# A change to a kernel

A Trainium2 kernel in Tile. Each change is traced through the code before it is run; then its result is given, and at the end why.

## The inputs

From the reference program:

~~~python
D_MODEL = 1024
BATCH = 1
SEQ = 256
DEPTH = 1
HEAD_DIM = 64
N_HEADS_A = 8
DILATED_PATTERNS = ((128, 1), (512, 4), (2048, 16))
N_HEADS_B = 4
DIFF_V_DIM = 2 * HEAD_DIM
WIDTH_A = N_HEADS_A * HEAD_DIM
WIDTH_B = N_HEADS_B * DIFF_V_DIM
N_ALIBI_HEADS = N_HEADS_A + N_HEADS_B
ALIBI_IDX_A = (0, 1, 3, 4, 6, 7, 9, 10)
ALIBI_IDX_B = (2, 5, 8, 11)
IN_SIZES = (WIDTH_A, WIDTH_A, WIDTH_A,
            N_HEADS_B * 2 * HEAD_DIM, N_HEADS_B * 2 * HEAD_DIM, WIDTH_B,
            D_MODEL, D_MODEL)
IN_TOTAL = sum(IN_SIZES)
Q_BLOCK = 128
MASK_VALUE = -1e30
N_EXPERTS = 32
TOP_K = 4
D_EXPERT = D_MODEL
SWIGLU_ALPHA = 1.702
SWIGLU_LIMIT = 7.0
MOE_BLOCK = 256
LN_EPS = 1e-5
SUBLN_EPS = 1e-5
DEEPNORM_ALPHA = (2.0 * DEPTH) ** 0.25
DEEPNORM_BETA = (8.0 * DEPTH) ** -0.25
kernel_name = "hybrid_dilated_diffattn_moe_encoder"
_drawn_inputs = setup_inputs
def setup_inputs(seed: int = 0) -> dict:
    key = jax.random.key(seed)
    ks = jax.random.split(key, 24)
    f32 = jnp.float32
    def nrm(k, shape, scale):
        return jax.random.normal(k, shape, f32) * scale
    col_scale = np.ones((IN_TOTAL,), np.float32)
    offs = np.concatenate([[0], np.cumsum(IN_SIZES)])
    col_scale[offs[2]:offs[3]] = DEEPNORM_BETA
    col_scale[offs[5]:offs[6]] = DEEPNORM_BETA
    return {
        "x": jax.random.normal(ks[0], (BATCH, SEQ, D_MODEL), f32),
        "w_in": nrm(ks[1], (DEPTH, D_MODEL, IN_TOTAL), D_MODEL ** -0.5) * jnp.asarray(col_scale),
        "b_in": nrm(ks[2], (DEPTH, IN_TOTAL), 0.01),
        "lambda_q1": nrm(ks[3], (DEPTH, HEAD_DIM), 0.1),
        "lambda_k1": nrm(ks[4], (DEPTH, HEAD_DIM), 0.1),
        "lambda_q2": nrm(ks[5], (DEPTH, HEAD_DIM), 0.1),
        "lambda_k2": nrm(ks[6], (DEPTH, HEAD_DIM), 0.1),
        "subln_g": 1.0 + nrm(ks[7], (DEPTH, DIFF_V_DIM), 0.02),
        "w_proj_a": nrm(ks[8], (DEPTH, WIDTH_A, D_MODEL), WIDTH_A ** -0.5),
        "w_proj_b": nrm(ks[9], (DEPTH, WIDTH_B, D_MODEL), WIDTH_B ** -0.5),
        "w_out": nrm(ks[10], (DEPTH, D_MODEL, D_MODEL), D_MODEL ** -0.5 * DEEPNORM_BETA),
        "b_out": nrm(ks[11], (DEPTH, D_MODEL), 0.01),
        "ln1_g": 1.0 + nrm(ks[12], (DEPTH, D_MODEL), 0.02),
        "ln1_b": nrm(ks[13], (DEPTH, D_MODEL), 0.02),
        "w_router": nrm(ks[14], (DEPTH, D_MODEL, N_EXPERTS), D_MODEL ** -0.5),
        "b_router": nrm(ks[15], (DEPTH, N_EXPERTS), 0.01),
        "w_up": nrm(ks[16], (DEPTH, N_EXPERTS, D_MODEL, 2 * D_EXPERT), D_MODEL ** -0.5),
        "b_up": nrm(ks[17], (DEPTH, N_EXPERTS, 2 * D_EXPERT), 0.01),
        "w_down": nrm(ks[18], (DEPTH, N_EXPERTS, D_EXPERT, D_MODEL), D_EXPERT ** -0.5 * DEEPNORM_BETA),
        "b_down": nrm(ks[19], (DEPTH, N_EXPERTS, D_MODEL), 0.01),
        "ln2_g": 1.0 + nrm(ks[20], (DEPTH, D_MODEL), 0.02),
        "ln2_b": nrm(ks[21], (DEPTH, D_MODEL), 0.02),
    }
def setup_inputs(seed=0):
    import zlib
    import numpy as np
    out = dict(_drawn_inputs(seed))
    spreads = {}
    factors = {'lambda_q1': 4.454,
     'lambda_k1': 3.542,
     'lambda_q2': 41.794,
     'subln_g': 6.367,
     'b_out': 4.079,
     'b_router': 4.124,
     'b_up': 8.0,
     'b_down': 8.0,
     'ln2_g': 8.695,
     'ln2_b': 8.113}
    for name, (base, spread) in spreads.items():
        noise = np.random.default_rng([zlib.crc32(name.encode()), seed]).standard_normal(out[name].shape)
        drawn = base * np.exp(spread * noise) if base else spread * noise
        out[name] = __import__('jax').numpy.asarray(drawn.astype(out[name].dtype))
    for name, factor in factors.items():
        out[name] = (out[name] * factor).astype(out[name].dtype)
    return out
~~~

## The kernel

This version passes the check below. Parts that the changes do not touch are left out, as marked.

~~~python
import math
from contextlib import ExitStack
import numpy as np
import concourse.bass as bass
import concourse.tile as tile
from concourse import mybir
from concourse._compat import with_exitstack
F32 = mybir.dt.float32
F32R = mybir.dt.float32r
BF16 = mybir.dt.bfloat16
I32 = mybir.dt.int32
AF = mybir.ActivationFunctionType
ALU = mybir.AluOpType
PSUM = bass.MemoryType.PSUM
DRAM = bass.MemoryType.DRAM
P = 128
D = 1024
T = 256
NT = T // P
KD = D // P
NE = 32
TOPK = 4
CAP = 64
HD = 64
FE = 1024
ALPHA = 2.0 ** 0.25
LAM0 = 0.8 - 0.6 * math.exp(0.0)
EPS = 1e-5
LIMIT = 7.0
SWA = 1.702
BIG = 3.0e38
SLOPES = (2.0 ** (-8.0 * np.arange(1, 13) / 12.0)).astype(np.float32)
IDX_A = (0, 1, 3, 4, 6, 7, 9, 10)
IDX_B = (2, 5, 8, 11)
C_ID, C_TRI, C_IO, C_DIST, C_NLC = 0, 128, 256, 384, 896
C_SEL = 1408
C_ALL = 1440
def constants():
    c = np.zeros((P, C_ALL), np.float32)
    p = np.arange(P)
    c[:, C_ID:C_ID + P] = np.eye(P)
    c[:, C_TRI:C_TRI + P] = (p[:, None] < p[None, :])
    c[:, C_IO:C_IO + P] = (p % CAP + 1)[None, :]
    c[:, C_SEL:] = (p[:, None] % NE == np.arange(NE)[None, :])
    t = np.arange(T)
    d = np.abs(t[:, None] - t[None, :])
    n = (d <= 64).astype(int) + (d % 4 == 0) + (d % 16 == 0)
    nlc = np.where(n > 0, -np.log(np.maximum(n, 1)), 1e30)
    for tt in range(NT):
        c[:, C_DIST + tt * T:C_DIST + (tt + 1) * T] = d[tt * P:(tt + 1) * P]
        c[:, C_NLC + tt * T:C_NLC + (tt + 1) * T] = nlc[tt * P:(tt + 1) * P]
    return c
def bcast(ap, n, inner):
    return bass.AP(tensor=ap.tensor, offset=ap.offset, ap=[[0, n], [1, inner]])
@with_exitstack
def encoder(ctx, tc, x, xt, w_mix, b_in, lam, b_out, ln1b, cols, b_r, w_ex, b_up, b_dn,
            cst, out):
    nc = tc.nc
    V, S, G, PE = nc.vector, nc.scalar, nc.gpsimd, nc.tensor
    big = ctx.enter_context(tc.tile_pool(name="big", bufs=1))
    const = ctx.enter_context(tc.tile_pool(name="const", bufs=1))
    small = ctx.enter_context(tc.tile_pool(name="small", bufs=2))
    moe = ctx.enter_context(tc.tile_pool(name="moe", bufs=1))
    SLOTS = ("a0", "qa", "qb", "tab", "v", "pt", "p", "gbc", "oa", "ob", "ga", "bup", "gb", "s0", "s1", "s2", "w0", "w1",
             "x0", "x1")
    def slot(n, dt=F32):
        return big.tile([P, 2048], dt, name=f"r_{n}", tag=f"r_{n}")
    def part(t, lo, n, a):
        return t[:, lo:lo + n].rearrange("p (a b) -> p a b", a=a)
    ident = const.tile([P, P], F32, name="ident")
    io1 = const.tile([P, P], F32, name="io1")
    ones = const.tile([P, P], F32, name="ones")
    V.memset(ones, 1.0)
    epsc = const.tile([P, 1], F32, name="epsc")
    V.memset(epsc, EPS)
    sel = const.tile([P, NE], BF16, name="sel")
    bupp = const.tile([P, 2 * FE], BF16, name="bupp")
    x1 = const.tile([P, NT, D], F32, name="x1")
    posm = const.tile([P, NT, NE], F32, name="posm")
    gat = const.tile([P, NT, NE], F32, name="gat")
    gatT = const.tile([NE + 1, NT, P], F32, name="gatT")
    cnti = const.tile([P, NE + 1], I32, name="cnti")
    here = {}
    stream = [("g", 0), ("u", 0)]
    for e in range(NE):
        stream += [(("g", e + 1), ("d", e), ("u", e + 1)), (("d", e),)][e == NE - 1]
    stream = [(b, e, m) for b, e in stream for m in range(4)]
    def load():
        n = len(here)
        b, e, m = stream[n]
        r = slot(SLOTS[n % len(SLOTS)])
        here[b, e, m] = part(r, 0, 2048, 2)
        c = 1024 if n == len(stream) - 1 else 2048
        for i in range(0, 2048, c):
            nc.sync.dma_start(r[:, i:i + c], w_ex[e, 4 * "gud".index(b) + m, :, i:i + c])
    def weights(b, e):
        while (b, e, 3) not in here:
            load()
        return lambda k: here[b, e, k // 2][:, k % 2]
    with ExitStack() as c1:
        c1.enter_context(tc.manual_schedule())
        psm = c1.enter_context(tc.tile_pool(name="psm", bufs=4, space=PSUM))
        pss = c1.enter_context(tc.tile_pool(name="pss", bufs=1, space=PSUM))
        pst = c1.enter_context(tc.tile_pool(name="pst", bufs=2, space=PSUM))
        xraw = x1.rearrange("p a (c t) -> p (a c) t", t=T)
        xtv = xt.rearrange("(k p) t -> p k t", p=P)
        sl = [slot(n) for n in ("s0", "s1", "s2")]
        slabs = {}
        def load_slab(n, c=2048):
            slabs[n] = sl[n % 3]
            for i in range(0, 2048, c):
                nc.sync.dma_start(slabs[n][:, i:i + c], w_mix[n, :, i:i + c])
        slabs[0] = sl[0]
        for k in range(0, 4, 2):
            nc.sync.dma_start(xraw[:, k:k + 2], xtv[:, k:k + 2])
            nc.sync.dma_start(slabs[0][:, k * 512:(k + 2) * 512], w_mix[0, :, k * 512:(k + 2) * 512])
        nc.sync.dma_start(xraw[:, 4:], xtv[:, 4:])
        bcol = const.tile([P, 73], F32, name="bcol")
        S.dma_start(bcol, cols[:, 0:73])
        load_slab(1)
        v = part(slot("v"), 0, 2048, NT)
        tb = slot("tab")
        dist, nlc, vbc = (part(tb, a, b, NT) for a, b in ((0, 512), (512, 512), (1024, 1024)))
        nc.sync.dma_start(vbc[:, 0], bcast(b_in[1024:1536], P, 512))
        load_slab(2)
        xs2 = [part(slot(n, F32R), 0, 2048, 4) for n in ("x0", "x1")]
        xhl = [xs2[k // 4][:, k % 4] for k in range(KD)]
        nbq = const.tile([P, 41], F32, name="nbq")
        V.tensor_scalar(nbq, bcol[:, :41], -0.125, None, op0=ALU.mult)
        g08 = const.tile([P, 1], F32, name="g08")
        V.tensor_scalar(g08, bcol[:, 40:41], 1.0 - LAM0, None, op0=ALU.mult)
        ws = [slot("w0", F32R), slot("w1", F32R)]
        pieces_in = {}
        def split(n):
            m, i = n // 4, n % 4
            src = slabs[m][:, i * 512:(i + 1) * 512]
            w = ws[n // 2 % 2][:, n % 2 * 1024:n % 2 * 1024 + 1024]
            h, l = w[:, :512], w[:, 512:]
            if m in (2, 3, 8, 9):
                S.activation(h, src, AF.Copy, scale=-0.125)
                V.scalar_tensor_tensor(l, src, -0.125, h.bitcast(F32), op0=ALU.mult, op1=ALU.subtract)
            else:
                S.copy(h, src)
                (G if i == 3 and m or i == 1 and 0 < m < 18 else V).tensor_sub(l, src, h.bitcast(F32))
            pieces_in[n] = w
            if i == 3 and m + 3 < 28:
                load_slab(m + 3)
        hooks = {}
        def at(n, f, *a):
            hooks.setdefault(n, []).append((f, a))
        def next_piece(n):
            for f, a in hooks.pop(n - 1, ()):
                f(*a)
            if n + 3 < 28 * 4:
                split(n + 3)
            return pieces_in.pop(n)
        def products_f(os, n):
            for i in range(4):
                w = next_piece(n + i)
                for j in range(2):
                    for a in range(2):
                        x2 = xhl[2 * i + a]
                        h, l = (w[:, b + a * 256 + j * P:b + a * 256 + (j + 1) * P] for b in (0, 512))
                        if i == 3 and a == 1:
                            PE.matmul(os[j][:, :T], l, x2[:, :T], start=False, stop=False)
                            PE.matmul(os[j], h, x2, start=False, stop=True)
                        else:
                            PE.matmul(os[j], h, x2, start=i == 0 and a == 0, stop=False)
                            PE.matmul(os[j][:, :T], l, x2[:, :T], start=False, stop=False)
        def products_t(os, n, data, ks, last):
            for i, k in enumerate(ks):
                w = next_piece(n + i)
                for tt in range(NT):
                    h, l = data(k, tt)
                    PE.matmul(os[tt], h, w[:, :512], start=k == 0, stop=False)
                    PE.matmul(os[tt], h, w[:, 512:], start=False, stop=False)
                    PE.matmul(os[tt], l, w[:, :512], start=False, stop=k == last)
        def products_q(o, w, i, tt):
            for a in range(2):
                k = 2 * i + a
                (h, l), wh, wl = merged(k, tt), w[:, a * 256:(a + 1) * 256], w[:, 512 + a * 256:512 + (a + 1) * 256]
                PE.matmul(o, h, wh, start=k == 0, stop=False)
                PE.matmul(o, h, wl, start=False, stop=False)
                PE.matmul(o, l, wh, start=False, stop=k == KD - 1)
        def banks():
            return [psm.tile([P, 512], F32, name="pt", tag="mm") for _ in range(2)]
        qk = [part(slot(n), 0, 2048, 8) for n in ("qa", "qb")]
        gates = [part(slot(n), 0, 2048, NT) for n in ("ga", "gb")]
        gbc = slot("gbc")
        def x_of(k, tt):
            return xhl[k][:, tt * P:(tt + 1) * P], xhl[k][:, T + tt * P:T + (tt + 1) * P]
        def unit(n):
            b, c, u = n // 6, n // 2 % 3, n % 2
            pt = banks()
            if n >= 12 or c == 0:
                products_t(pt, 4 * n, x_of, range(KD), KD - 1)
            else:
                products_f(pt, 4 * n)
            for i in range(2):
# ... lines 200 to 205 left out
                elif c == 0:
                    V.tensor_add(v[:, i, b * 512:b * 512 + 512], pt[i], vbc[:, b])
                else:
                    f = 12 * b + 4 * (c - 1) + 2 * u + i
                    o = qk[b][:, 4 * (c - 1) + 2 * u + i]
                    S.activation(o, pt[i][:, :T], AF.Identity, bias=(bcol if c == 2 else nbq)[:, f:f + 1], scale=1.0)
                    V.tensor_add(o, pt[i][:, T:], o)
        rp, rt = slot("p"), slot("pt")
        ps_ = [part(rp, i * 512, 512, NT) for i in range(4)]
        pTs = [part(rt, i * 512, 512, NT) for i in range(2)]
        tabs_ = [part(rt, 1024 + i * 512, 512, NT) for i in range(2)]
        count = {}
        def turn(name, ts):
            count[name] = count.get(name, -1) + 1
            return ts[count[name] % len(ts)]
        oT = [part(slot(n, F32R), 0, 2048, 8) for n in ("oa", "ob")]
        ob = moe.tile([P, 4, T], F32, name="ob", tag="y")
        def table(head, masked):
            t = turn("tab", tabs_)
            if masked:
                S.activation(t, dist, AF.Copy, scale=float(SLOPES[head]))
                G.tensor_add(t, t, nlc)
            else:
                S.activation(t, dist, AF.Copy, scale=float(SLOPES[head]))
            return t
        def softmaxes(b, c, tabs):
            sc = pss.tile([P, 2, NT, T], F32, name="sc")
            for tt in range(NT):
                for j in range(2):
                    js = slice(j * HD, (j + 1) * HD)
                    PE.matmul(sc[:, j, tt], qk[b][js, c, tt * P:(tt + 1) * P], qk[b][js, 4 + c], start=True, stop=True)
            nm = small.tile([P, 4], F32, name="nm")
            z = small.tile([P, 4], F32, name="z")
            ps = []
            for j in range(2):
                p = turn("p", ps_)
                for tt in range(NT):
                    i = 2 * j + tt
                    s = moe.tile([P, T], F32, name="s", tag=("gc", "sg", "at", "y2")[i])
# ... lines 245 to 248 left out
            rz = small.tile([P, 4], F32, name="rz")
# ... lines 250 to 252 left out
        def transposed(p, e):
            tp = pst.tile([P, NT, T], F32, name="pt", tag="tp")
            for st in range(NT):
                for tt in range(NT):
                    PE.transpose(tp[:, st, tt * P:(tt + 1) * P], p[:, tt, st * P:(st + 1) * P], ident)
            t = turn("pT", pTs)
            (S.copy if e is S else V.tensor_copy)(t, tp)
            return t
        def scaled_a(hp):
            ps, rz = held[0, hp]
            for j in range(2):
                V.tensor_scalar(ps[j][:, 0], ps[j][:, 0], rz[:, 2 * j:2 * j + 1], None, op0=ALU.mult)
                S.activation(ps[j][:, 1], ps[j][:, 1], AF.Copy, scale=rz[:, 2 * j + 1:2 * j + 2])
        def turned_a(hp):
            held[0, hp] = [transposed(p, e) for p, e in zip(held[0, hp][0], (S, V))]
        def values_a(hp):
            pts = held.pop((0, hp))
            pv = psm.tile([P, 512], F32, name="pv", tag="mm")[:, :T]
            for st in range(NT):
                for j in range(2):
                    c = (2 * hp + j) * HD
                    PE.matmul(pv[j * HD:(j + 1) * HD], v[:, st, c:c + HD], pts[j][:, st], start=st == 0,
                              stop=st == NT - 1)
            S.copy(oT[0][:, hp], pv)
            V.tensor_sub(oT[0][:, 4 + hp], pv, oT[0][:, hp].bitcast(F32))
        def scaled_b(h):
            (p1, p2), rz = held[1, h]
            nl2 = small.tile([P, 2], F32, name="nl2")
            V.tensor_scalar(nl2, rz[:, 2:4], nlam, None, op0=ALU.mult)
            for tt in range(NT):
                S.activation(p2[:, tt], p2[:, tt], AF.Copy, scale=nl2[:, tt:tt + 1])
                V.scalar_tensor_tensor(p1[:, tt], p1[:, tt], rz[:, tt:tt + 1], p2[:, tt], op0=ALU.mult, op1=ALU.add)
        def turned_b(h):
            held[1, h] = transposed(held[1, h][0][0], S)
        def values_b(h):
            dT = held.pop((1, h))
            pv = psm.tile([P, 512], F32, name="pv", tag="mm")[:, :T]
            c = 512 + h * P
            for st in range(NT):
                PE.matmul(pv, v[:, st, c:c + P], dT[:, st], start=st == 0, stop=st == NT - 1)
            S.copy(ob[:, h], pv)
        def squares_b():
            sq = part(rp, 0, 1024, 4)
            ms = pst.tile([P, 512], F32, name="pt", tag="tp")
            for h in range(4):
                S.activation(sq[:, h], ob[:, h], AF.Square)
                for tt in range(NT):
                    i = 2 * h + tt
                    PE.matmul(ms[:, i:i + 1], sq[:, h, tt * P:(tt + 1) * P], ones[:, 0:1], start=True, stop=True)
            S.activation(rq, ms[:, 0:8], AF.Sqrt, bias=epsc, scale=1.0 / P)
            V.reciprocal(rq, rq)
        def subln_b():
            rb = pss.tile([P, 8, P], F32, name="sc")
            for i in range(8):
                PE.matmul(rb[:, i], rq[:, i:i + 1].to_broadcast([P, P]), ident, start=True, stop=True)
            for h in range(4):
                V.scalar_tensor_tensor(ob[:, h], ob[:, h], g08, rb[:, 2 * h:2 * h + 2].rearrange("p a b -> p (a b)"),
                                       op0=ALU.mult, op1=ALU.mult)
            S.copy(oT[1][:, 0:4], ob)
            V.tensor_sub(oT[1][:, 4:8], ob, oT[1][:, 0:4].bitcast(F32))
        rq = small.tile([P, 8], F32, name="rq")
        lamt = moe.tile([P, 4, HD], F32, name="lamt", tag="oh", bufs=2)
        wr = moe.tile([P, KD, NE], F32, name="wr", tag="ot", bufs=2)
        trif = moe.tile([P, P], F32, name="trif", tag="ot", bufs=2)
        brr = small.tile([1, NE], F32, name="brr")
        def small_loads():
            nc.sync.dma_start(tb[:, 0:1024], cst[:, C_DIST:C_DIST + 1024])
            nc.sync.dma_start(ident, cst[:, C_ID:C_ID + P])
            nc.sync.dma_start(vbc[:, 1], bcast(b_in[2560:3072], P, 512))
            nc.sync.dma_start(lamt.rearrange("p a b -> p (a b)"), bcast(lam, P, 4 * HD))
        def more_loads():
            nc.sync.dma_start(wr.rearrange("p a b -> p (a b)"), cols[:, 73:73 + KD * NE])
            nc.sync.dma_start(brr, b_r[None, :])
            nc.sync.dma_start(trif, cst[:, C_TRI:C_TRI + P])
            nc.sync.dma_start(io1, cst[:, C_IO:C_IO + P])
            nc.sync.dma_start(sums, cst[:, C_SEL:])
        def x_loads():
            for tt in range(NT):
                nc.sync.dma_start(xs[:, tt], x[tt * P:(tt + 1) * P])
            nc.sync.dma_start(bo, bcast(b_out, P, D))
        def gate_rows():
            nc.sync.dma_start(gbc, bcast(b_in[3072:5120], P, 2048))
        def lambdas():
            lp = moe.tile([P, 2, HD], F32, name="lp", tag="og")
            V.tensor_mul(lp, lamt[:, 0:2], lamt[:, 2:4])
            ls = small.tile([P, 2], F32, name="ls")
            V.tensor_reduce(ls, lp, axis=mybir.AxisListType.X, op=ALU.add)
            le = small.tile([P, 2], F32, name="le")
            S.activation(le, ls, AF.Exp)
            V.tensor_sub(nlam, le[:, 1:2], le[:, 0:1])
            V.tensor_scalar(nlam, nlam, -LAM0, None, op0=ALU.add)
# ... lines 344 to 358 left out
        def bias_op():
            if bias_ops:
                bias_ops.pop(0)()
        xs = x1
        bo = moe.tile([P, D], F32, name="bo", tag="xe0")
        def residual_in(tt):
            V.scalar_tensor_tensor(xs[:, tt], xs[:, tt], ALPHA, bo, op0=ALU.mult, op1=ALU.add)
        def gate_sigmoids():
            S.activation(gates[0], gates[0], AF.Sigmoid)
            S.activation(gates[1][:, :, 0:512], gates[1][:, :, 0:512], AF.Sigmoid)
        wrg = const.tile([P, KD, NE], F32, name="wrg")
        sums = const.tile([P, NE], F32, name="sums")
        lgb = const.tile([1, NE], F32, name="lgb")
        csm = const.tile([P, NE], F32, name="csm")
        lgbb = const.tile([P, NE], F32, name="lgbb")
        ones16 = const.tile([P, P], BF16, name="ones16")
        tri16 = const.tile([P, P], BF16, name="tri16")
        def router_parts(i):
# ... lines 377 to 380 left out
            elif i == 1:
                pl = pst.tile([P, 512], F32, name="pt", tag="tp")
# ... lines 383 to 390 left out
            else:
                pl = pst.tile([P, 512], F32, name="pt", tag="tp")
                PE.matmul(pl[:, 64:64 + NE], ones[0:1], lgb, start=True, stop=True)
                V.tensor_copy(lgbb, pl[:, 64:64 + NE])
        nlam = const.tile([P, 1], F32, name="nlam")
        def x_parts(k):
            q, xr = slice(k % 4, k % 4 + 2), xraw[:, k:k + 2]
            S.copy(xs2[k // 4][:, q, :T], xr)
            V.tensor_sub(xs2[k // 4][:, q, T:], xr, xs2[k // 4][:, q, :T].bitcast(F32))
        dummy = small.tile([P, 1], F32, name="dummy")
        tables = {}
        def tables_a(hp):
            tables[0, hp] = [table(IDX_A[2 * hp + j], True) for j in range(2)]
        def table_b(h):
            tables[1, h] = [table(IDX_B[h], False)] * 2
        def scores(b, c):
            softmaxes(b, c, tables.pop((b, c)))
# ... lines 408 to 441 left out
        def merged(k, tt):
            return mh[:, k, tt * P:(tt + 1) * P], ml[:, k, tt * P:(tt + 1) * P]
        def merge(h, br):
            pt = banks()
            products_t(pt, 80 + 8 * h + 4 * br, lambda k, tt: (oT[br][:, k, tt * P:(tt + 1) * P],
                                                              oT[br][:, 4 + k, tt * P:(tt + 1) * P]), range(4), 3)
            for tt in range(NT):
                c = slice(h * 512, (h + 1) * 512)
                g = gates[br][:, tt, c]
                V.tensor_mul(g, pt[tt], g)
                if br:
                    V.tensor_add(g, g, gates[0][:, tt, c])
        def merged_turned(h, tts):
            for tt in tts:
                tp = pst.tile([P, 4, P], F32, name="pt", tag="tp")
                for k in range(4):
                    PE.transpose(tp[:, k], gates[1][:, tt, (4 * h + k) * P:(4 * h + k + 1) * P], ident)
                o = slice(4 * h, 4 * h + 4), slice(tt * P, (tt + 1) * P)
                S.copy(mh[:, o[0], o[1]], tp)
                V.tensor_sub(ml[:, o[0], o[1]], tp, mh[:, o[0], o[1]].bitcast(F32))
# ... lines 462 to 468 left out
        st = const.tile([P, NT, 4, 6], F32, name="st")
        lgq = pss.tile([P, NT, 512], F32, name="lgq", tag="sc")
        lgp = lgq[:, :, P:P + NE]
        lq = const.tile([P, NT, P], F32, name="lq")
        def turned_x(u, tt, xT):
            tp = pst.tile([P, 2, P], F32, name="pt", tag="tp")
            for j in range(2):
                PE.transpose(tp[:, j], xs[:, tt, (2 * u + j) * P:(2 * u + j + 1) * P], ident)
            S.copy(xT[:, tt], tp)
        def logits(u, tt, xT):
            for j in range(2):
                k = 2 * u + j
                g = slice(k % 4 * NE, (k % 4 + 1) * NE)
                if u < 3:
                    PE.matmul(lgq[g, tt, :P], wrg[:, k], xT[:, tt, j], start=k < 4, stop=k >= 2)
                else:
                    PE.matmul(lgp[:, tt], xT[:, tt, j], wrg[:, k], start=False, stop=j == 1)
        def summed(u, tt, py):
            xq = xs[:, tt, u * 256:(u + 1) * 256]
            V.tensor_add(xq, py[tt], xq)
            V.bn_stats(st[:, tt, u], xq)
        mv = small.tile([P, NT, 2], F32, name="mv")
        rs = small.tile([P, NT], F32, name="rs")
        ri = small.tile([P, NT], F32, name="ri")
        nmr = small.tile([P, NT], F32, name="nmr")
        lg = const.tile([P, NT, NE], F32, name="lg")
        top = const.tile([P, NT, 8], F32, name="top")
        nv1 = small.tile([P, NT], F32, name="nv1")
        rep = const.tile([P, NT, NE], F32, name="rep")
        ex = const.tile([P, NT, NE], F32, name="ex")
        s16 = const.tile([P, NT, NE], BF16, name="s16")
        zs = small.tile([P, NT], F32, name="zs")
        V.memset(top, BIG)
        def stats(tt):
            V.bn_aggr(mv[:, tt], st[:, tt].rearrange("p a b -> p (a b)"))
            S.activation(rs[:, tt:tt + 1], mv[:, tt, 1:2], AF.Sqrt, bias=epsc, scale=1.0)
            V.reciprocal(ri[:, tt:tt + 1], rs[:, tt:tt + 1])
        def normed(tt):
            t = slice(tt, tt + 1)
            V.scalar_tensor_tensor(nmr[:, t], mv[:, tt, 0:1], -1.0, ri[:, t], op0=ALU.mult, op1=ALU.mult)
            for q in range(2):
                c = slice(q * 512, (q + 1) * 512)
                S.activation(x1[:, tt, c], xs[:, tt, c], AF.Identity, bias=nmr[:, t], scale=ri[:, t])
        def largest(tt):
            V.scalar_tensor_tensor(lg[:, tt], lgp[:, tt], ri[:, tt:tt + 1], lgbb, op0=ALU.mult, op1=ALU.add)
            t8 = small.tile([P, 8], F32, name="t8")
            V.max(t8, lg[:, tt])
            V.tensor_copy(top[:, tt, :TOPK], t8[:, :TOPK])
            V.match_replace(rep[:, tt], top[:, tt], lg[:, tt], -BIG)
            V.tensor_scalar(s16[:, tt], rep[:, tt], -1e38, None, op0=ALU.is_lt)
        xTs = [moe.tile([P, NT, 2, P], F32, name="xT", tag=t) for t in ("gc", "sg", "at", "y2")]
        def both(f, u):
            for tt in range(NT):
                f(u, tt, xTs[u])
        def logit_sums():
            for tt in range(NT):
                PE.matmul(lgp[:, tt], lq[:, tt], sums, start=True, stop=False)
# ... lines 526 to 529 left out
        py = banks()
# ... lines 531 to 534 left out
        py = banks()
# ... lines 536 to 539 left out
        for tt in range(NT):
            summed(2, tt, [p[:, :256] for p in py])
        py = [p[:, :256] for p in banks()]
        pieces = [next_piece(108 + i) for i in range(4)]
        def quarter(tt, i):
            products_q(py[tt], pieces[i], i, tt)
# ... lines 546 to 550 left out
        for tt in range(NT):
# ... lines 552 to 570 left out
        rk = pst.tile([P, 512], F32, name="pt", tag="tp")
        for tt in range(NT):
# ... lines 573 to 580 left out
    def onehot(pos):
        oh = moe.tile([P, NT, 2, CAP], F32, name="oh", tag="oh", bufs=2)
        sh = [P, NT, 2, CAP]
        V.tensor_tensor(oh, io1[:, :].rearrange("p (a b) -> p a b", a=2)[:, None].to_broadcast(sh),
                        pos[:, :, :, None].to_broadcast(sh), op=ALU.is_equal)
        return oh
    def gather_half(ps, oh, xe, h, tag="m"):
        px = ps.tile([P, 4, P], F32, name="px", tag=tag)
        for k in range(4):
            for tt in range(NT):
                PE.matmul(px[:, k], x1[:, tt, (4 * h + k) * P:(4 * h + k + 1) * P],
                          oh[:, tt].rearrange("p a b -> p (a b)"), start=tt == 0, stop=tt == NT - 1)
        for k in range(4):
            f = 41 + 4 * h + k
            S.activation(xe[:, 4 * h + k], px[:, k], AF.Identity, bias=bcol[:, f + 8:f + 9], scale=bcol[:, f:f + 1])
    def gates_of(ps, oh, i, g):
        sh = [P, NT, 2, CAP]
        og = moe.tile([P, NT, 2, CAP], F32, name="og", tag="og")
        V.tensor_mul(og, oh[:, :, i:i + 1].to_broadcast(sh), g[:, :, None, None].to_broadcast(sh))
        po = ps.tile([P, NT, P], F32, name="po", tag="m")
        for tt in range(NT):
            PE.transpose(po[:, tt], og[:, tt].rearrange("p a b -> p (a b)"), ident)
        ot = moe.tile([P, NT, P], F32, name="ot", tag="ot", bufs=2)
        V.tensor_copy(ot, po)
        return ot
    def up(ps, tag, xe, i, w, bias, o, hooks=()):
        pu = ps.tile([P, 512], F32, name="p" + tag)
        hooks = dict(hooks)
        for h in range(2):
            bias(pu[h * CAP:(h + 1) * CAP], o + h * 512)
        for k in range(KD):
            for h in range(2):
                PE.matmul(pu[h * CAP:(h + 1) * CAP], xe[:, k, i * CAP:(i + 1) * CAP],
                          w(k)[:, h * 512:(h + 1) * 512], start=False, stop=k == KD - 1)
            if k in hooks:
                hooks[k]()
        return pu
    def gate(pg):
        gc = moe.tile([P, 512], F32, name="gc", tag="gc")
        V.tensor_scalar(gc, pg, LIMIT, None, op0=ALU.min)
        sg = moe.tile([P, 512], F32, name="sg", tag="sg")
        S.activation(sg, gc, AF.Sigmoid, scale=SWA)
        V.tensor_mul(sg, sg, gc)
        return sg
    def glu(pu, sg):
        uc = moe.tile([P, 512], F32, name="uc", tag="gc")
        V.tensor_scalar(uc, pu, LIMIT, -LIMIT, op0=ALU.min, op1=ALU.max)
        V.scalar_tensor_tensor(uc, uc, 1.0, sg, op0=ALU.add, op1=ALU.mult)
        return uc
    def turned(ps, a):
        pa = ps.tile([P, 4, P], F32, name="pa", tag="m")
        for j in range(4):
            PE.transpose(pa[:, j], a[:, j * P:(j + 1) * P], ident)
        at = moe.tile([P, 4, P], F32, name="at", tag="at")
        S.copy(at, pa)
        return at
    def down(ps, at, w):
        pd = ps.tile([P, 512], F32, name="pd")
        for k in range(KD):
            for dh in range(2):
                PE.matmul(pd[dh * CAP:(dh + 1) * CAP], at[:, k % 4, k // 4 * CAP:(k // 4 + 1) * CAP],
                          w(k)[:, dh * 512:(dh + 1) * 512], start=k == 0, stop=k == KD - 1)
        y = moe.tile([P, 512], F32, name="y2", tag="y2")
        S.copy(y, pd)
        return y
    def routed(o, tt, dh, ot, y, start, stop):
        q = slice(dh * CAP, (dh + 1) * CAP)
        PE.matmul(o, ot[q, tt], y[q], start=start, stop=stop)
    with ExitStack() as c2:
        acc_ps = c2.enter_context(tc.tile_pool(name="acc_ps", bufs=1, space=PSUM, reuse_waits="tile"))
        ps = c2.enter_context(tc.tile_pool(name="ps", bufs=1, space=PSUM, reuse_waits="tile"))
        acc = [[acc_ps.tile([P, 512], F32, name=f"acc{tt}{dh}") for dh in range(2)] for tt in range(NT)]
        ordered = ExitStack()
        ordered.enter_context(tc.manual_schedule())
        def softmax4():
            for tt in range(NT):
                S.activation(ex[:, tt], lg[:, tt], AF.Exp, bias=nv1[:, tt:tt + 1], scale=1.0)
            V.tensor_mul(ex, ex, s16)
            V.tensor_reduce(zs, ex, axis=mybir.AxisListType.X, op=ALU.add)
            S.activation(dummy, zs[:, 0:1], AF.Sigmoid)
            V.reciprocal(zs, zs)
            V.tensor_mul(gat, ex, zs[:, :, None].to_broadcast([P, NT, NE]))
        def counts():
            ct = ps.tile([P, NE], F32, name="ct", tag="m")
            for tt in range(NT):
                PE.matmul(ct, ones16, s16[:, tt], start=tt == 0, stop=tt == NT - 1)
            cnt = const.tile([P, NE + 1], F32, name="cnt")
            V.tensor_copy(cnt[:, :NE], ct)
            V.tensor_reduce(cnt[:, NE:], cnt[:, :NE], axis=mybir.AxisListType.X, op=ALU.max)
            V.tensor_copy(cnti, cnt)
        bdn = moe.tile([NE + 1, D], F32, name="bdn", tag="y")
        V.memset(gatT[NE:NE + 1], ALPHA)
        def down_biases():
            gt = ps.tile([P, T], F32, name="gt", tag="m")
            for tt in range(NT):
                PE.transpose(gt[:NE, tt * P:(tt + 1) * P], gat[:, tt], ident)
            V.tensor_copy(gatT[:NE], gt[:NE].rearrange("e (a b) -> e a b", a=NT))
            for tt in range(NT):
                for dh in range(2):
                    PE.matmul(acc[tt][dh], gatT[:, tt], bdn[:, dh * 512:(dh + 1) * 512], start=False, stop=False)
        def spread(c, m):
            pr = ps.tile([P, 512], F32, name="pr", tag="m")
            for k in range(4):
                PE.matmul(pr[:, k * P:(k + 1) * P], bcol[:, c + k:c + k + 1].to_broadcast([P, P]), m, start=True, stop=True)
            return pr
        def residual(dh):
            ai = moe.tile([P, P], F32, name="ai", tag="og")
            V.tensor_scalar(ai, ident, ALPHA, None, op0=ALU.mult)
            pr = spread(41 + 4 * dh, ai)
            xg = moe.tile([P, NT, 512], F32, name="xg", tag="y")
            for tt in range(NT):
                V.tensor_mul(xg[:, tt], x1[:, tt, dh * 512:(dh + 1) * 512], pr)
                PE.matmul(acc[tt][dh], ident, xg[:, tt], start=False, stop=False)
        def bias_of(e):
            def bias(o, c):
                PE.matmul(o, sel[:, e:e + 1].to_broadcast([P, CAP]), bupp[:, c:c + 512], start=True, stop=False)
            return bias
        xes, ohs, ots, ys, acts = {}, {}, {}, {}, {}
        def prepare(q):
            ohs[q] = onehot(posm[:, :, 2 * q:2 * q + 2])
            xes[q] = moe.tile([P, KD, P], F32, name="xe", tag=f"xe{q % 2}")
        def gate_of(e, hooks=()):
            acts[e] = gate(up(ps, "g", xes[e // 2], e % 2, weights("g", e), bias_of(e), 0, hooks))
        def up_of(e, hooks=()):
            acts[e] = glu(up(ps, "u", xes[e // 2], e % 2, weights("u", e), bias_of(e), FE, hooks), acts[e])
        def turn_of(e):
            acts[e] = turned(ps, acts[e])
        def down_of(e):
            ys[e] = down(ps, acts.pop(e), weights("d", e))
        def gates_for(e):
            ots[e] = gates_of(ps, ohs[e // 2], e % 2, gat[:, :, e])
        def combine(e):
            ot, y = ots.pop(e), ys.pop(e)
            for tt in range(NT):
                for dh in range(2):
                    routed(acc[tt][dh], tt, dh, ot, y, e == 0, e == NE - 1)
        prepare(0)
        for h in range(2):
            gather_half(ps, ohs[0], xes[0], h, ("m", "pd")[h])
        softmax4()
        S.dma_start(bdn[:NE], b_dn)
        S.dma_start(bdn[NE:], ln1b[None, :])
        gate_of(0, {3: counts})
        up_of(0, {3: lambda: gates_for(0)})
        for e in range(NE):
# ... lines 726 to 728 left out
            def first(n=n, nq=nq):
                prepare(nq)
                gather_half(ps, ohs[nq], xes[nq], 0)
            if n < NE:
                hooks = {5: lambda e=e: turn_of(e)}
                if more:
                    hooks[1] = first
                if n == NE - 1:
                    rows2, fo = part(slot(SLOTS[4]), 0, 2048, 2), part(slot(SLOTS[5]), 0, 2048, 2)
                    def rows(j, dh):
                        S.copy(rows2[:, j, dh * 512:(dh + 1) * 512], spread(57 + 8 * j + 4 * dh, ident))
                    for k, a in zip((1, 2, 3, 4), ((0, 0), (0, 1), (1, 0), (1, 1))):
                        hooks[k] = lambda a=a: rows(*a)
                gate_of(n, hooks)
            else:
                S.activation(dummy, ots[e][:, 0, 0:1], AF.Sqrt, bias=epsc, scale=0.0)
                turn_of(e)
            down_of(e)
            if n < NE:
                hooks = {2: lambda e=e: combine(e), 6: lambda n=n: gates_for(n)}
                if more:
                    hooks[4] = lambda nq=nq: gather_half(ps, ohs[nq], xes[nq], 1)
                up_of(n, hooks)
            if e == 15:
                down_biases()
            if e in (17, 19):
                residual((e - 17) // 2)
            if e == 3:
                most = nc.values_load(cnti[0:1, NE:NE + 1], min_val=0, max_val=T)
        combine(NE - 1)
        def final(h):
            ms = small.tile([P, NT, 2], F32, name="ms2")
            rr = small.tile([P, NT], F32, name="rr2")
            rs = small.tile([P, NT], F32, name="rs2")
            nm = small.tile([P, 1], F32, name="nm2")
            sts = [small.tile([P, 2, 6], F32, name=f"st2{tt}") for tt in range(NT)]
            def stats(tt, i):
                V.bn_stats(sts[tt][:, i], h[tt][i])
            def root(tt):
                V.bn_aggr(ms[:, tt], sts[tt].rearrange("p a b -> p (a b)"))
                S.activation(rr[:, tt:tt + 1], ms[:, tt, 1:2], AF.Sqrt, bias=epsc, scale=1.0)
            def block(tt, i):
                c = slice(i * 512, (i + 1) * 512)
                o, r = fo[:, tt, c], rs[:, tt:tt + 1]
                if (tt, i) == (0, 1):
                    S.activation(o, h[tt][i], AF.Identity, bias=nm, scale=r)
                    G.tensor_mul(o, o, rows2[:, 0, c])
                    G.tensor_add(o, o, rows2[:, 1, c])
                else:
                    V.scalar_tensor_tensor(o, h[tt][i], ms[:, tt, 0:1], rows2[:, 0, c], op0=ALU.subtract, op1=ALU.mult)
                    V.scalar_tensor_tensor(o, o, r, rows2[:, 1, c], op0=ALU.mult, op1=ALU.add)
                ((S if (tt, i) == (0, 1) else nc.sync)).dma_start(out[tt * P:(tt + 1) * P, c], o)
            stats(0, 0)
            stats(0, 1)
            root(0)
            stats(1, 0)
            V.reciprocal(rs[:, 0:1], rr[:, 0:1])
            V.scalar_tensor_tensor(nm, ms[:, 0, 0:1], -1.0, rs[:, 0:1], op0=ALU.mult, op1=ALU.mult)
            stats(1, 1)
            root(1)
            V.reciprocal(rs[:, 1:2], rr[:, 1:2])
            for b in ((0, 0), (1, 0), (1, 1), (0, 1)):
                block(*b)
        final(acc)
        ordered.close()
        with tc.If(most > CAP), ExitStack() as c3:
            dr = c3.enter_context(tc.tile_pool(name="dr", bufs=1, space=DRAM))
            hs = part(slot(SLOTS[0]), 0, 2048, NT)
            for tt in range(NT):
                for i in range(2):
                    V.tensor_copy(hs[:, tt, i * 512:(i + 1) * 512], acc[tt][i])
            pg = part(slot(SLOTS[1]), 0, 2 * NE * NT, NE)
            for tt in range(NT):
                V.tensor_copy(pg[:, :, tt], posm[:, tt])
                V.tensor_copy(pg[:, :, NT + tt], gat[:, tt])
            pgd = dr.tile([P, NE, 2 * NT], F32, name="pgd")
            nc.sync.dma_start(pgd, pg)
            with tc.For_i(0, NE, 1) as e:
                n = nc.values_load(cnti[0:1, bass.ds(e, 1)], min_val=0, max_val=T)
                with tc.If(n > CAP):
                    ws = {}
                    names = iter(SLOTS[2:4] + SLOTS[6:])
                    for m in range(12):
                        r = slot(next(names))
                        ws["gud"[m // 4], m % 4] = part(r, 0, 2048, 2)
                        nc.sync.dma_start(r, w_ex[bass.ds(e, 1), m].rearrange("a p n -> p (a n)"))
                    r2 = slot(next(names))
                    rc = slot(next(names))
                    bt = r2[0:1]
                    nc.sync.dma_start(bt, b_up[bass.ds(e, 1)])
                    pc = rc[:, 0:2 * NT]
                    nc.sync.dma_start(pc, pgd[:, bass.ds(e, 1)].rearrange("p a c -> p (a c)"))
                    def bias(o, c):
                        PE.matmul(o, ones[0:1, :CAP], bt[:, c:c + 512], start=True, stop=False)
                    for m, b0 in enumerate((CAP, 3 * CAP)):
                        with tc.If(n > b0):
                            pos = small.tile([P, NT, 2], F32, name="pos")
                            for i in range(2):
                                V.tensor_scalar(pos[:, :, i], pc[:, :NT], float(-b0 - i * CAP), None, op0=ALU.add)
                            oh = onehot(pos)
                            xe = moe.tile([P, KD, P], F32, name="xe", tag="xe0")
                            for h in range(2):
                                gather_half(ps, oh, xe, h)
                            for i in range(2):
                                w = lambda b: lambda k: ws[b, k // 2][:, k % 2]
                                ot = gates_of(ps, oh, i, pc[:, NT:])
                                sg = gate(up(ps, "g", xe, i, w("g"), bias, 0))
                                a = glu(up(ps, "u", xe, i, w("u"), bias, FE), sg)
                                y = down(ps, turned(ps, a), w("d"))
                                for tt in range(NT):
                                    for dh in range(2):
                                        pc2 = ps.tile([P, 512], F32, name="pc2", tag="m")
                                        routed(pc2, tt, dh, ot, y, True, True)
                                        hv = hs[:, tt, dh * 512:(dh + 1) * 512]
                                        V.tensor_add(hv, hv, pc2)
            final([[hs[:, tt, i * 512:(i + 1) * 512] for i in range(2)] for tt in range(NT)])
_INS = ["x", "xt", "w_mix", "b_in", "lam", "b_out", "ln1_b", "cols",
        "b_router", "w_ex", "b_up", "b_down", "cst"]
def kernel(**inputs):
    import concourse.bacc as bacc
    from concourse.bass_utils import run_bass_kernel_spmd
    a = {k: np.asarray(v)[0] for k, v in inputs.items()}
    a["xt"] = np.ascontiguousarray(a["x"].T)
    a["lam"] = np.concatenate([a["lambda_q1"], a["lambda_q2"], a["lambda_k1"], a["lambda_k2"]])
    rows = np.concatenate([a[k] for k in ("b_in", "subln_g", "ln1_g", "ln1_b", "ln2_g", "ln2_b")]).reshape(-1, P)
    wr = a["w_router"].reshape(KD, P, NE).transpose(1, 0, 2).reshape(P, KD * NE)
    a["cols"] = np.concatenate([rows.T, wr], axis=1)
    a["cst"] = constants()
    def tiles(w, r0, rows, columns):
        w = w[r0:r0 + rows * P].reshape(rows, P, -1, columns).transpose(2, 1, 0, 3)
        return w.reshape(-1, P, 2048)
    def wide(w):
        h = [tiles(w, r, 4, 512) for r in range(0, len(w), 512)]
        return np.stack(h, axis=1).reshape(-1, P, 2048)
    wi = a["w_in"]
    a["w_mix"] = np.concatenate(
        [wide(wi[:, 1024:1536]), tiles(wi[:, :1024], 0, KD, 256), wide(wi[:, 2560:3072]), tiles(wi[:, 1536:2560], 0, KD, 256)]
        + [wide(wi[:, 3072:])]
        + [wide(a[w][:, h * 512:(h + 1) * 512]) for h in range(2) for w in ("w_proj_a", "w_proj_b")]
        + [wide(a["w_out"][:, :512]), tiles(a["w_out"][:, 512:], 0, KD, 256)])
    up = a["w_up"].reshape(NE, 4, 2, P, 2, FE).transpose(0, 4, 1, 3, 2, 5).reshape(NE, 8, P, 2048)
    dn = a["w_down"].reshape(NE, 4, 2, P, D).transpose(0, 1, 3, 2, 4).reshape(NE, 4, P, 2048)
    a["w_ex"] = np.concatenate([up, dn], axis=1)
    nc = bacc.Bacc("TRN2", target_bir_lowering=False, num_devices=1)
    arrays, args = {}, []
    for name in _INS:
        v = np.ascontiguousarray(a[name])
        arrays["in_" + name] = v
        args.append(nc.dram_tensor("in_" + name, v.shape, mybir.dt.from_np(v.dtype), kind="ExternalInput").ap())
    o = nc.dram_tensor("out_0", (T, D), F32, kind="ExternalOutput").ap()
    with tile.TileContext(nc) as tc:
        encoder(tc, *args, o)
    r = run_bass_kernel_spmd(nc, [arrays], core_ids=[0])
    return r.results[0]["out_0"].reshape(1, T, D)
~~~

## The check

Each version is built for the chip and then run in the instruction-level simulator with its race detector on. The run must end, and the outputs must be finite and agree with the reference within bounds. A version can fail by a data race, a semaphore race, a deadlock, NaN or inf, wrong values, a read of memory that it has not written, or a refusal by the build. The simulator fills memory that was never written with NaN and refuses most reads of bytes that still belong to an earlier tile. Tile gives a tile its slot at its first write; tiles of one tag take their slots in the order in which the code first writes them, while other ready work may be reordered; a deadlock over slots is found when the kernel is built.

## Change 1, to the kernel above

~~~diff
--- before.py
+++ after.py
@@ -53,7 +53,7 @@
 def bcast(ap, n, inner):
     return bass.AP(tensor=ap.tensor, offset=ap.offset, ap=[[0, n], [1, inner]])
 @with_exitstack
-def encoder(ctx, tc, x, xt, w_mix, b_in, lam, b_out, ln1b, cols, b_r, w_ex, b_up, b_dn,
+def encoder(ctx, tc, x, xt, w_mix, b_in, lam, b_out, ln1b, ln2g, ln2b, cols, b_r, w_ex, w_last, b_up, b_dn,
             cst, out):
     nc = tc.nc
     V, S, G, PE = nc.vector, nc.scalar, nc.gpsimd, nc.tensor
@@ -91,8 +91,9 @@
         r = slot(SLOTS[n % len(SLOTS)])
         here[b, e, m] = part(r, 0, 2048, 2)
         c = 1024 if n == len(stream) - 1 else 2048
+        src = w_last[m] if (b, e) == ("d", NE - 1) else w_ex[e, 4 * "gud".index(b) + m]
         for i in range(0, 2048, c):
-            nc.sync.dma_start(r[:, i:i + c], w_ex[e, 4 * "gud".index(b) + m, :, i:i + c])
+            nc.sync.dma_start(r[:, i:i + c], src[:, i:i + c])
     def weights(b, e):
         while (b, e, 3) not in here:
             load()
@@ -735,6 +736,9 @@
                     hooks[1] = first
                 if n == NE - 1:
                     rows2, fo = part(slot(SLOTS[4]), 0, 2048, 2), part(slot(SLOTS[5]), 0, 2048, 2)
+                    gb2 = moe.tile([2, 512], F32, name="gb2", tag="y")
+                    for j, r in enumerate((ln2g, ln2b)):
+                        S.dma_start(gb2[j:j + 1], r[None, 0:512])
                     def rows(j, dh):
                         S.copy(rows2[:, j, dh * 512:(dh + 1) * 512], spread(57 + 8 * j + 4 * dh, ident))
                     for k, a in zip((1, 2, 3, 4), ((0, 0), (0, 1), (1, 0), (1, 1))):
@@ -743,7 +747,8 @@
             else:
                 S.activation(dummy, ots[e][:, 0, 0:1], AF.Sqrt, bias=epsc, scale=0.0)
                 turn_of(e)
-            down_of(e)
+            if e < NE - 1:
+                down_of(e)
             if n < NE:
                 hooks = {2: lambda e=e: combine(e), 6: lambda n=n: gates_for(n)}
                 if more:
@@ -755,42 +760,86 @@
                 residual((e - 17) // 2)
             if e == 3:
                 most = nc.values_load(cnti[0:1, NE:NE + 1], min_val=0, max_val=T)
-        combine(NE - 1)
+        at, ot = acts.pop(NE - 1), ots.pop(NE - 1)
+        weights("d", NE - 1)
+        pds = [ps.tile([P, 256], F32, name="pd2", tag=t) for t in ("pd", "pg")]
+        sts = [small.tile([P, 2, 6], F32, name=f"st2{tt}") for tt in range(NT)]
+        hg = moe.tile([P, NT, 512], F32, name="hg", tag="xe0")
+        def last_products(dh, ks):
+            for k in ks:
+                w = part(here["d", NE - 1, 2 * dh + k // 4].rearrange("p a b -> p (a b)"), 0, 2048, 4)
+                for h in range(2):
+                    PE.matmul(pds[dh][h * CAP:(h + 1) * CAP], at[:, k % 4, k // 4 * CAP:(k // 4 + 1) * CAP],
+                              w[:, k % 4, h * 256:(h + 1) * 256], start=k == 0, stop=k == KD - 1)
+        def last_sums(dh):
+            y = moe.tile([P, 256], F32, name="yl", tag=("y2", "gc")[dh])
+            S.copy(y, pds[dh])
+            for tt in range(NT):
+                for h in range(2):
+                    q = slice(h * CAP, (h + 1) * CAP)
+                    PE.matmul(acc[tt][dh][:, h * 256:(h + 1) * 256], ot[q, tt], y[q], start=False, stop=h == 1)
+        last_products(0, range(KD))
+        last_products(1, range(2))
+        last_sums(0)
+        for tt in range(NT):
+            V.bn_stats(sts[tt][:, 0], acc[tt][0])
+        for tt in range(NT):
+            V.tensor_mul(hg[:, tt], acc[tt][0], rows2[:, 0, :512])
+        last_products(1, range(2, KD))
+        last_sums(1)
+        ms2 = small.tile([P, NT, 2], F32, name="ms2")
+        rr = small.tile([P, NT], F32, name="rr2")
+        rs = small.tile([P, NT], F32, name="rs2")
+        mr = small.tile([P, NT, 2], F32, name="mr2")
+        V.memset(mr, 1.0)
+        mrT = moe.tile([2, NT, P], F32, name="mrT", tag="oh", bufs=2)
+        dg = moe.tile([P, NT, P], F32, name="dg", tag="og")
+        def scales(tt):
+            t = slice(tt, tt + 1)
+            V.bn_stats(sts[tt][:, 1], acc[tt][1])
+            V.bn_aggr(ms2[:, tt], sts[tt].rearrange("p a b -> p (a b)"))
+            S.activation(rr[:, t], ms2[:, tt, 1:2], AF.Sqrt, bias=epsc, scale=1.0)
+        def shifts(tt):
+            t = slice(tt, tt + 1)
+            V.reciprocal(rs[:, t], rr[:, t])
+            V.scalar_tensor_tensor(mr[:, tt, 0:1], ms2[:, tt, 0:1], -1.0, rs[:, t], op0=ALU.mult, op1=ALU.mult)
+            S.activation(dg[:, tt], ident, AF.Copy, scale=rs[:, t])
+            tp = ps.tile([2, P], F32, name="tp2", tag="m")
+            PE.transpose(tp, mr[:, tt], ident)
+            pb = ps.tile([P, 512], F32, name="pb", tag=("pu", "pd")[tt])
+            PE.matmul(pb, dg[:, tt], hg[:, tt], start=True, stop=False)
+            S.copy(mrT[:, tt], tp)
+            PE.matmul(pb, mrT[:, tt], gb2, start=False, stop=True)
+            return pb
+        def second(tt):
+            o, h = fo[:, tt, 512:], acc[tt][1]
+            V.scalar_tensor_tensor(o, h, ms2[:, tt, 0:1], rows2[:, 0, 512:], op0=ALU.subtract, op1=ALU.mult)
+            V.scalar_tensor_tensor(o, o, rs[:, tt:tt + 1], rows2[:, 1, 512:], op0=ALU.mult, op1=ALU.add)
+            nc.sync.dma_start(out[tt * P:(tt + 1) * P, 512:], o)
+        scales(0)
+        scales(1)
+        pbs = [shifts(0), shifts(1)]
+        for tt in range(NT):
+            S.copy(fo[:, tt, :512], pbs[tt])
+            S.dma_start(out[tt * P:(tt + 1) * P, :512], fo[:, tt, :512])
+            second(tt)
+        ordered.close()
         def final(h):
             ms = small.tile([P, NT, 2], F32, name="ms2")
             rr = small.tile([P, NT], F32, name="rr2")
             rs = small.tile([P, NT], F32, name="rs2")
-            nm = small.tile([P, 1], F32, name="nm2")
-            sts = [small.tile([P, 2, 6], F32, name=f"st2{tt}") for tt in range(NT)]
-            def stats(tt, i):
-                V.bn_stats(sts[tt][:, i], h[tt][i])
-            def root(tt):
+            for tt in range(NT):
+                for i in range(2):
+                    V.bn_stats(sts[tt][:, i], h[tt][i])
                 V.bn_aggr(ms[:, tt], sts[tt].rearrange("p a b -> p (a b)"))
                 S.activation(rr[:, tt:tt + 1], ms[:, tt, 1:2], AF.Sqrt, bias=epsc, scale=1.0)
-            def block(tt, i):
-                c = slice(i * 512, (i + 1) * 512)
-                o, r = fo[:, tt, c], rs[:, tt:tt + 1]
-                if (tt, i) == (0, 1):
-                    S.activation(o, h[tt][i], AF.Identity, bias=nm, scale=r)
-                    G.tensor_mul(o, o, rows2[:, 0, c])
-                    G.tensor_add(o, o, rows2[:, 1, c])
-                else:
+                V.reciprocal(rs[:, tt:tt + 1], rr[:, tt:tt + 1])
+                for i in range(2):
+                    c = slice(i * 512, (i + 1) * 512)
+                    o, r = fo[:, tt, c], rs[:, tt:tt + 1]
                     V.scalar_tensor_tensor(o, h[tt][i], ms[:, tt, 0:1], rows2[:, 0, c], op0=ALU.subtract, op1=ALU.mult)
                     V.scalar_tensor_tensor(o, o, r, rows2[:, 1, c], op0=ALU.mult, op1=ALU.add)
-                ((S if (tt, i) == (0, 1) else nc.sync)).dma_start(out[tt * P:(tt + 1) * P, c], o)
-            stats(0, 0)
-            stats(0, 1)
-            root(0)
-            stats(1, 0)
-            V.reciprocal(rs[:, 0:1], rr[:, 0:1])
-            V.scalar_tensor_tensor(nm, ms[:, 0, 0:1], -1.0, rs[:, 0:1], op0=ALU.mult, op1=ALU.mult)
-            stats(1, 1)
-            root(1)
-            V.reciprocal(rs[:, 1:2], rr[:, 1:2])
-            for b in ((0, 0), (1, 0), (1, 1), (0, 1)):
-                block(*b)
-        final(acc)
-        ordered.close()
+                    nc.sync.dma_start(out[tt * P:(tt + 1) * P, c], o)
         with tc.If(most > CAP), ExitStack() as c3:
             dr = c3.enter_context(tc.tile_pool(name="dr", bufs=1, space=DRAM))
             hs = part(slot(SLOTS[0]), 0, 2048, NT)
@@ -842,8 +891,8 @@
                                         hv = hs[:, tt, dh * 512:(dh + 1) * 512]
                                         V.tensor_add(hv, hv, pc2)
             final([[hs[:, tt, i * 512:(i + 1) * 512] for i in range(2)] for tt in range(NT)])
-_INS = ["x", "xt", "w_mix", "b_in", "lam", "b_out", "ln1_b", "cols",
-        "b_router", "w_ex", "b_up", "b_down", "cst"]
+_INS = ["x", "xt", "w_mix", "b_in", "lam", "b_out", "ln1_b", "ln2_g", "ln2_b",
+        "cols", "b_router", "w_ex", "w_last", "b_up", "b_down", "cst"]
 def kernel(**inputs):
     import concourse.bacc as bacc
     from concourse.bass_utils import run_bass_kernel_spmd
@@ -869,6 +918,7 @@
     up = a["w_up"].reshape(NE, 4, 2, P, 2, FE).transpose(0, 4, 1, 3, 2, 5).reshape(NE, 8, P, 2048)
     dn = a["w_down"].reshape(NE, 4, 2, P, D).transpose(0, 1, 3, 2, 4).reshape(NE, 4, P, 2048)
     a["w_ex"] = np.concatenate([up, dn], axis=1)
+    a["w_last"] = wide(a["w_down"][NE - 1])
     nc = bacc.Bacc("TRN2", target_bir_lowering=False, num_devices=1)
     arrays, args = {}, []
     for name in _INS:
~~~

### Trace

1. Hunks in order.
- The signature and `_INS` gain `ln2g`, `ln2b`, `w_last`, in matching positions.
- `load` takes `w_last[m]` for ("d", 31).
- `gb2` [2, 512], tag "y", is loaded on the ScalarE queue at n = 31.
- `down_of(31)` and `combine(31)` are dropped.
- A new tail adds `pds` (tags pd, pg), `hg` (xe0), `yl` (y2, gc), `mrT` (oh), `dg` (og), `tp` (m), `pb` (pu, pd), and `sts`, `mr`, `rr`, `rs`, `ms2`.
- `final` is simplified, uses the outer `sts`, and is called only inside the `If`.
- The host adds `w_last = wide(w_down[31])`.

2. Layout of `w_last`. `tiles(w, r, 4, 512)` gives [column block 2, P, 4×512]. Stacking r = 0, 512 on axis 1 gives m = 2·dh + k//4, which the code uses as `2 * dh + k // 4`. For dh = 1, k = 5: slab 3, chunk 1, rows 640..767, columns 512 + h·256. `at[:, 1, 64:128]` is feature chunk 5, as in `down`. The indices agree.

3. `pds` groups. `pds[dh][h*64:(h+1)*64]` starts at k == 0 for each h. The Trainium skill, PSUM — Partial Sum Buffer, states that a first matmul clears bits only in the quadrants it writes. h = 0 covers quadrants 0-1 and h = 1 covers 2-3, so neither clears the other. `pds[0]` and `pds[1]` have different tags, hence different banks. The pause after k = 1 in `pds[1]` has no write to that bank in it.

4. Bank count. `acc` takes 4 banks. `up` names its tile "p"+tag, giving pg and pu, and pd and m make 8. No tag is new. `pb` at [P, 512] fp32 is one bank.

5. `last_sums`. `gates_of` broadcasts over the axis of size 2, so `ot` rows 0..63 and 64..127 are equal. `ot[q, tt]` with `y[q]` therefore routes column half h·256 of block dh. `start=False` adds where bits are set, and `combine(0)` set them over all 512 columns. `stop` marks the last matmul. The values close.

6. Can two row tiles write one bank together? With dh = 0 the loop issues these four:
- tt 0, h 0: operands at partitions 0..63, output `acc[0][0][:, 0:256]`.
- tt 0, h 1: partitions 64..127, output `acc[0][0][:, 256:512]`.
- tt 1, h 0 and h 1: the same pair into `acc[1][0]`.

The Trainium skill, TensorE: Matmul & The Clock Gate, states that the row tile follows the operands' start partition and that matmuls of different row groups run concurrently. Both outputs span 128 partitions of one bank, so they share every quadrant. The PSUM page states that two row tiles of one tiling mode writing one bank and quadrant raise a collision error, and that software must separate them. Tile gives two TensorE instructions queue order only. The two column ranges are disjoint, and no instruction stands between them.

The old `combine` differs: `routed(acc[tt][dh], ...)` sent rows 0..63 to `acc[tt][0]` and rows 64..127 to `acc[tt][1]`, separate banks. In `softmaxes`, `sc[:, j]` is 2×256 fp32, so each j has its own bank. The new pair is an unseparated bank conflict, on every schedule, four times over.

7. Slot waits under `manual_schedule`.
- y: `gb2` follows `xg`, last read at e = 19.
- pd: `pds[0]` follows the `pd` of expert 30, already copied out.
- pg: freed by `gate` of expert 31.
- y2: `ys[30]` is read by `combine(30)`, hooked in `up_of(31)`.
- gc: `uc` of 31 is read by `turn_of(31)`, earlier than `last_sums(1)`.
- xe0: `xes[14]` is last read by `up_of(29)`.
- oh, two buffers: `ohs[14]` is free after `gates_for(29)`.
- og: read by the transposes of `gates_for(31)`.
- m: the second `tp` waits for `S.copy(mrT[:, 0], tp)`, which is issued earlier.
- `pb` 1 on pd waits for `S.copy(y, pds[0])`, also earlier.

No cycle forms. Lines 726 to 728, which set n, nq and more, are left out.

8. Weight slots. The stream has 96×4 = 384 entries. ("d", 31) is n = 380..383, slots 0..3, apart from `rows2` and `fo` in slots 4 and 5. At `gate_of(31)` those hold n = 364, 365. The order g0, u0, then (g e+1, d e, u e+1) puts u30 at block 2 + 3·29 + 2 = 91, which is n = 364..367. u30 was consumed at e = 29, before the hooks write `rows2`. Later loads run from n = 368 (slot 8) to 383 (slot 3) and skip both slots.

9. First reads.
- `gb2` rows 0 and 1 are written by DMA.
- `mr` is set to 1.0, then column 0 is overwritten. The transpose reads both columns.
- `tp` [2, 128] is fully written.
- `sts[tt][:, 0]` and `[:, 1]` are written before `bn_aggr`.
- `rows2[:, 0]` comes from `spread(57...)`. In `cols`, b_in is 0..39, subln 40, ln1_g 41..48, ln1_b 49..56, ln2_g 57..64.

Nothing unwritten is read.

10. Arithmetic of the first half. `pb` = diag(rs)·(acc·g) + (−mean·rs)·g + 1·b, which equals (acc − mean)·rs·g + b. The second half uses the old two-instruction form. The residual and the biases are in `acc` from e = 15, 17 and 19.

11. Operands. `V.tensor_mul(hg, acc, rows2)` has one PSUM input. `mrT` and `gb2` both start at partition 0 with K = 2. The DMAs read SBUF only. The GpSimd instructions are gone from `final`. SBUF growth is small: `hg` is 4096 bytes against `xe` at 8×128×4 = 4096, `dg` is 1024 against `og` at 1024, and `gb2` and `mrT` fit their tags.

12. Other engines on the banks. `bn_stats` and `tensor_mul` read `acc[tt][0]` after its writes, while TensorE moves to `pds[1]` and `acc[tt][1]`. ScalarE reads `pbs[tt]` while VectorE reads `acc[tt][1]`, a different bank. `shifts(0)` follows tt 1, h 1 with a transpose into m, again another bank. Tile orders the cross-engine pairs by dependency.

13. The overflow branch. `sts` now lives across the `If`, one tile per tag with two buffers. `final` takes the second buffers of ms2, rr2 and rs2. The branch reads `w_ex`, whose layout is unchanged. It rewrites `out` after earlier stores; that ordering already existed between the two `final` calls.

14. Weighing. Layout, slots, values and first reads close. One fault remains: the back-to-back matmuls into `acc[tt][dh][:, h * 256:(h + 1) * 256]` from row tiles 0 and 64, with only queue order between them. It is first met in `last_sums(0)` and does not depend on the schedule. A refusal by the builder of this pattern is possible but rests on nothing printed. The forecast is a PSUM bank conflict reported as a data race.

Verdict before the run: it fails with a data race (chance of passing: 17 in 100).

### Result

The version failed with a data race.

~~~text
PsumBankConflict: PSUM bank conflict (core 0): PE WRITE(acc00_1931) and the earlier PE WRITE(acc00_1931) both use PSUM bank 0, partitions 0-31, and nothing orders them: the earlier instruction is PE instruction #3377 and engine PE is only synchronized with PE instructions through #3372. PSUM collision: two Tensor Engine matmuls from different row tiles (stationary operands at SBUF partitions 0 and 64, tiling mode 64x128) write the same PSUM bank quadrant (partitions 0-127 and 0-127) without ordering. The PE array runs different row tiles of one tiling mode concurrently; on trn2 this is NRT error 1004 (PSUM_COLLISION) at 4 or more fp32 columns per matmul and silently wrong sums at 1-2 columns.
Prior Instruction I-5900 :  PE Matmult wait:S[Activation_49]>=473 out=[dt.float32@acc00_1931_set:[[512, 128], [1, 256]]] in=[dt.float32@yl_5898_set:[[256, 64], [1, 256]], dt.float32@ot_5849_set:[[256, 64], [1, 128]]] start_tensor_calc=False stop_tensor_calc=False tile_size=(64, 128) tile_position=(0, 0) 
Current Instruction I-5901 :  PE Matmult out=[dt.float32@acc00_1931_set+256:[[512, 128], [1, 256]]] in=[dt.float32@yl_5898_set+16384:[[256, 64], [1, 256]], dt.float32@ot_5849_set+16384:[[256, 64], [1, 128]]] start_tensor_calc=False stop_tensor_calc=True tile_size=(64, 128) tile_position=(64, 0)  update:S[PE_49]+=6
~~~

## Trying a fix

Step 6 found it: I-5900 and I-5901 are the h = 0 and h = 1 products of `last_sums(0)` for tt 0, `yl` against `ot`, into `acc00`. The repair must leave one row tile per bank; `combine` still separates its banks.

~~~diff
--- before.py
+++ after.py
@@ -773,10 +773,11 @@
                               w[:, k % 4, h * 256:(h + 1) * 256], start=k == 0, stop=k == KD - 1)
         def last_sums(dh):
-            y = moe.tile([P, 256], F32, name="yl", tag=("y2", "gc")[dh])
-            S.copy(y, pds[dh])
-            for tt in range(NT):
-                for h in range(2):
-                    q = slice(h * CAP, (h + 1) * CAP)
-                    PE.matmul(acc[tt][dh][:, h * 256:(h + 1) * 256], ot[q, tt], y[q], start=False, stop=h == 1)
+            y = moe.tile([P, 512], F32, name="yl", tag=("y2", "gc")[dh])
+            V.memset(y, 0.0)
+            for h in range(2):
+                q = slice(h * CAP, (h + 1) * CAP)
+                S.copy(y[q, h * 256:(h + 1) * 256], pds[dh][q])
+            for tt in range(NT):
+                PE.matmul(acc[tt][dh], ot[:, tt], y, start=False, stop=True)
         last_products(0, range(KD))
         last_products(1, range(2))
~~~

One 128-row product per bank replaces each pair. With `y` block diagonal, rows 0 to 63 add only to columns 0 to 255 and rows 64 to 127 only to 256 to 511; the zeros cancel the repeated gates. `yl` grows to 2048 bytes, which tags y2 and gc already hold. The memset waits only for earlier readers of its slot. A pass is likely; the remaining risk lies in the tail that had not yet run, such as the K = 2 product into `pb`. Chance of passing: 85 in 100.

The patched version passed the check.

The run confirms that the tail ends with agreeing values; the patched version was not run on a chip. The patch cures the fault: each bank gets one full-height product. It gives up half of the contraction to zeros and adds a memset. In the forecast, "The memset waits only for earlier readers of its slot" is false: in `last_sums(1)` it also stands behind two `bn_stats` and two `tensor_mul` in VectorE's queue. "The repair must leave one row tile per bank" is too strict: an ordering between the two products would also do.

## Why change 1 failed

The deciding rule stands in the message and in the Trainium skill, PSUM — Partial Sum Buffer, which agree: two row tiles of one tiling mode may not write one bank quadrant unordered, and from 4 fp32 columns the chip returns error 1004. These matmuls write 256 columns, so a chip would be expected to raise the error too (not run).

Before the change `combine` was protected because `dh` picked both the row tile and the bank.

The trace in hindsight. The trace's forecast was right, and step 6 decided it: it named the pair that the message reports, first met in `last_sums(0)`. The other three pairs have the same form but were not reached.

Step 11's "The DMAs read SBUF only" is false: the `gb2` loads read `ln2g` and `ln2b` from DRAM, and `load` reads `w_last` from DRAM. None touches PSUM, so the verdict stands.

Steps 7 and 8 rest on n = e + 1, likely set in left-out lines. The first result settles the doubt in step 14: the builder accepted the pattern and found no slot deadlock. The failing run did not reach the tail that steps 10 and 12 describe. The patched version ran it to the end, with agreeing values and no report of a race. Whether the overflow branch of step 13 was entered is not shown.

To carry over. When a change splits a matmul so that its operands start at different SBUF partitions (0 and 64), list the bank and quadrants that each piece writes. Where two pieces share a quadrant of a bank, disjoint columns do not separate their row tiles: give each its own bank, order them, or use one matmul over all 128 partitions.
